# A change to a kernel

A Trainium2 kernel in Tile for eight cores. Each change is traced through the code before it is run; then its result is given, and at the end why.

## The inputs

From the reference program:

~~~python
D_MODEL = 1024
BATCH = 1
SEQ = 512
DEPTH = 1
N_Q_HEADS = 16
N_KV_HEADS = 2
HEAD_DIM = 64
Q_GROUP = N_Q_HEADS // N_KV_HEADS
WINDOW = 128
BLOCK = 128
ATTN_W = N_Q_HEADS * HEAD_DIM
KV_W = N_KV_HEADS * HEAD_DIM
N_BUCKETS = 32
MAX_DISTANCE = 128
LRU_W = D_MODEL
LRU_BLOCKS = 8
LRU_BW = LRU_W // LRU_BLOCKS
CONV_W = 4
LRU_C = 8.0
N_EXPERTS = 16
N_GROUPS = 4
EXPERTS_PER_GROUP = N_EXPERTS // N_GROUPS
TOP_K = 2
EXPERT_FF = 512
ALPHA = (2 * DEPTH) ** 0.25
BETA = (8 * DEPTH) ** -0.25
LN_EPS = 1e-5
IN_SPLITS = (ATTN_W, KV_W, KV_W, LRU_W, LRU_W, D_MODEL, D_MODEL)
IN_W = sum(IN_SPLITS)
kernel_name = "hybrid_swa_rglru_grouped_moe_deepnorm_adaln"
~~~

The reference program's inputs, by name, type and shape, before any split over the cores:

~~~text
x: bfloat16 [1, 512, 1024]
c: bfloat16 [1, 1024]
ada_w: bfloat16 [1, 1024, 6144]
ada_b: bfloat16 [1, 6144]
w_in: bfloat16 [1, 1024, 5376]
attn_sink: bfloat16 [1, 16]
rel_bias: bfloat16 [32, 16]
conv_w: bfloat16 [1, 4, 1024]
conv_b: bfloat16 [1, 1024]
lru_wa: bfloat16 [1, 8, 128, 128]
lru_ba: bfloat16 [1, 1024]
lru_wx: bfloat16 [1, 8, 128, 128]
lru_bx: bfloat16 [1, 1024]
lru_lambda: bfloat16 [1, 1024]
w_out: bfloat16 [1, 1024, 1024]
ln1_g: bfloat16 [1, 1024]
ln1_b: bfloat16 [1, 1024]
router_w: bfloat16 [1024, 16]
router_b: bfloat16 [16]
moe_w_gate: bfloat16 [1, 16, 1024, 512]
moe_w_up: bfloat16 [1, 16, 1024, 512]
moe_w_down: bfloat16 [1, 16, 512, 1024]
ln2_g: bfloat16 [1, 1024]
ln2_b: bfloat16 [1, 1024]
~~~

## The kernel

This version passes the check below.

~~~python
import contextlib
import math
import numpy as np
import ml_dtypes
from concourse import bass, mybir
from concourse.libnrt import ArmIdentity, fabric_of
F32 = mybir.dt.float32
BF = mybir.dt.bfloat16
I32 = mybir.dt.int32
ALU = mybir.AluOpType
AF = mybir.ActivationFunctionType
AX = mybir.AxisListType
ET = mybir.EngineType
ALL = ("core_a", "core_b", "hbm")
GRP = [list(range(8))]
ALPHA = 2.0 ** 0.25
EPS = 1e-5
NB = 32
def input_shard_spec():
    return {
        "c": (None, ALL),
        "ada_w": (None, ALL, None),
        "attn_sink": (None, ALL),
        "rel_bias": (None, ALL),
        "conv_w": (None, None, ALL),
        "conv_b": (None, ALL),
        "lru_wa": (None, ALL, None, None),
        "lru_ba": (None, ALL),
        "lru_wx": (None, ALL, None, None),
        "lru_bx": (None, ALL),
        "lru_lambda": (None, ALL),
        "ln2_g": (None, ALL),
        "ln2_b": (None, ALL),
        "moe_w_gate": (None, "core_a", None, "hbm"),
        "moe_w_up": (None, "core_a", None, "hbm"),
        "moe_w_down": (None, "core_a", "hbm", None),
    }
def _bucket(dist):
    me = NB // 2
    d = np.maximum(dist, 0)
    df = np.maximum(d, 1).astype(np.float32)
    large = me + (np.log(df / me) / math.log(128 / me) * (NB - me)).astype(np.int32)
    large = np.minimum(large, NB - 1)
    return np.where(d < me, d, large).astype(np.int32)
def _consts():
    p = np.arange(128)
    ident = np.eye(128).astype(ml_dtypes.bfloat16)
    anti = ident[::-1]
    tri = (p[:, None] < p[None, :]).astype(ml_dtypes.bfloat16)
    base = np.tile((np.array([0, 511, 512, 1023]) - 256) * np.array([1, -1, 1, -1]), (128, 4))
    sign = np.tile(np.array([1, -1, 1, -1]), (128, 4))
    first = np.tile(np.array([3, 2, 1, 0], dtype=np.int32), (128, 4)).view(np.float32)
    j = np.arange(8)
    pcol = p[:, None] + 128 * j[None, :] - np.where(j < 4, 256, 767)[None, :]
    cf = np.concatenate([base, sign, first, pcol], 1).astype(np.float32)
    oh = np.zeros((128, 128))
    dist = 127 - p
    oh[_bucket(dist), p] = 1
    cb = np.concatenate([anti, tri, cf.view(ml_dtypes.bfloat16)], 1)
    ident = np.concatenate([ident, oh.astype(ml_dtypes.bfloat16)], 1)
    return np.ascontiguousarray(ident), np.ascontiguousarray(cb)
def kernel(tc, ins, outs):
    nc = tc.nc
    V, S, G, T = nc.vector, nc.scalar, nc.gpsimd, nc.tensor
    id_np, cb_np = _consts()
    d_id = nc.inline_tensor(id_np, name="c_id")
    d_cb = nc.inline_tensor(cb_np, name="c_all")
    with contextlib.ExitStack() as st:
        sb = st.enter_context(tc.sbuf_pool(name="sb", bufs=1))
        pm = st.enter_context(tc.psum_pool(name="pm", bufs=4))
        pd = st.enter_context(tc.psum_pool(name="pd", bufs=4))
        dr = st.enter_context(tc.tile_pool(name="dr", bufs=1, space=bass.MemoryType.DRAM))
        st.enter_context(tc.manual_schedule(engines={ET.PE, ET.Activation, ET.DVE, ET.Pool, ET.SP}))
        cnt = [0]
        shared = {"snd2": "snd", "R2": "uT", "oall": "Y", "PT": "adaw", "X": "xs", "ax1": "tr", "z2": "ti",
                  "zg": "th", "zc": "w2"}
        def t(shape, dt=F32, name=None):
            return sb.tile(shape, dt, name=name, tag=shared.get(name, name))
        def pmt(shape=(128, 512), dt=F32):
            cnt[0] += 1
            return pm.tile(list(shape), dt, name=f"pm{cnt[0]}", tag="pm")
        def pdt(shape=(128, 512), dt=F32):
            cnt[0] += 1
            return pd.tile(list(shape), dt, name=f"pd{cnt[0]}", tag="pd")
        def sync_dep(later, earlier):
            tc.add_manual_dep(later.ins, earlier.ins.name,
                              mybir.DependencyInfo(mybir.DependencyClass.Sync, mybir.DependencyReason.DATA), reason="load pacing")
        ident_oh = t([128, 256], BF, "ident")
        ident, oh32 = ident_oh[:, 0:128], ident_oh[0:32, 128:256]
        ccol = t([128, 1], BF, "ccol")
        lamc = t([128, 1], BF, "lamc")
        prow = t([48, 128], BF, "prow")
        prow2 = t([23, 128], BF, "prow2")
        adaw = t([128, 6144], BF, "adaw")
        xs = t([128, 4, 1024], BF, "xs")
        wa = t([128, 128], BF, "wa")
        wx = t([128, 128], BF, "wx")
        rel = t([32, 2], BF, "rel")
        sinkb = t([128, 2], BF, "sinkb")
        cb = t([128, 368], BF, "cb")
        rwb = t([128, 8, 16], BF, "rwb")
        rbb = t([128, 16], BF, "rbb")
        lnr = t([128, 4, 128], BF, "lnr")
        cact = t([128, 4], F32, "cact")
        zerow = t([128, 512], BF, "zerow")
        maa = t([128, 8, 16], F32, "maa")
        V.memset(cact[:], 0.0)
        S.activation(cact[:, 3:4], cact[:, 3:4], AF.Tanh)
        for a in range(2):
            nc.sync.dma_start(out=adaw[:, 1024 * a:1024 * a + 1024], in_=ins["ada_w"][0, :, 1024 * a:1024 * a + 1024])
        S.dma_start(out=ccol[:], in_=ins["c"][:, :].rearrange("o p -> p o"))
        S.dma_start(out=prow[0:48, :], in_=ins["ada_b"][:, :].rearrange("o (r p) -> (o r) p", p=128))
        S.dma_start(out=ident_oh[:], in_=d_id[:, :])
        V.memset(zerow[:], 0.0)
        first = contextlib.ExitStack()
        cc1 = first.enter_context(tc.collective(replica_groups=GRP, shared_outs=[maa[:]], sems=1))
        nc.sync.dma_start(out=lamc[:], in_=ins["lru_lambda"][:, :].rearrange("o p -> p o"))
        pieces = (range(0, 2), range(2, 3), range(3, 4))
        def xload(r):
            return nc.sync.dma_start(out=xs[:, r[0]:r[-1] + 1, :], in_=ins["x"][0, 128 * r[0]:128 * r[-1] + 128, :].rearrange("(a p) f -> p a f", p=128))
        xload(pieces[0])
        xload(pieces[1])
        nc.sync.dma_start(out=prow2[22:23, :], in_=ins["lru_bx"][:, :])
        pid = nc.sync.partition_id()
        quad = pid // 4
        G.dma_start(out=rel[:], in_=ins["rel_bias"][:, :])
        G.dma_start(out=prow2[16:20, :], in_=ins["conv_w"][0, :, :])
        G.dma_start(out=prow2[20:21, :], in_=ins["conv_b"][:, :])
        G.dma_start(out=prow2[21:22, :], in_=ins["lru_ba"][:, :])
        anti = cb[:, 0:128]
        tri = cb[:, 128:256]
        cf = cb[:, 256:368].bitcast(F32)
        base4 = cf[:, 0:16]
        sign4 = cf[:, 16:32]
        first4 = cb[:, 256:368].bitcast(I32)[:, 32:48]
        pcol = cf[:, 48:56]
        onesb = t([128, 128], BF, "onesb")
        qz = t([128, 2, 512], BF, "qz")
        vz = t([128, 4, 2, 128], BF, "vz")
        lxp = t([128, 515], BF, "lxp")
        erow = t([2, 384], BF, "erow")
        onesf = t([128, 128], F32, "onesf")
        V.memset(erow[:], -1e30)
        V.memset(onesb[:], 1.0)
        V.memset(onesf[:], 1.0)
        V.memset(lxp[:, 0:3], 0.0)
        warm0 = pmt()
        def heat(n, dst):
            for i in range(n):
                T.matmul(dst[:], zerow[:, 0:128], zerow[:], start=True, stop=True)
        pidT = T.partition_id()
        heat(5, warm0)
        V.memset(vz[:], 0.0)
        V.memset(qz[64:128, :, :], 0.0)
        S.activation(cact[:, 0:1], ccol[:], AF.Tanh, scale=0.5)
        V.tensor_scalar(cact[:, 1:2], cact[:, 0:1], 0.5, 0.5, ALU.mult, ALU.add)
        V.tensor_tensor(cact[:, 2:3], cact[:, 1:2], ccol[:], ALU.mult)
        chl = t([128, 2], BF, "chl")
        V.tensor_copy(chl[:, 0:1], cact[:, 2:3])
        V.tensor_tensor(chl[:, 1:2], cact[:, 2:3], chl[:, 0:1], ALU.subtract)
        mod = t([128, 48], F32, "mod")
        def mod_part(lo, hi, nm):
            n = hi - lo
            ps = pmt([128, n, 2])
            for j in range(n):
                mm = T.matmul(ps[:, j, :], adaw[:, 128 * (lo + j):128 * (lo + j + 1)], chl[:], start=True, stop=True)
            part = t([128, n], F32, "mp" + nm)
            return part, V.tensor_reduce(part[:], ps[:, :, :], AX.X, ALU.add), mm
        px = [pdt([128, 2, 512], BF) for _ in range(4)]
        def xtrans(h):
            for k in range(8):
                for a in pieces[h]:
                    T.transpose(px[k // 2][:, k % 2, 128 * a:128 * a + 128], xs[:, a, 128 * k:128 * k + 128], ident)
        part1, red1, mm1 = mod_part(0, 16, "a")
        sp = t([128, 4], F32, "sp")
        V.tensor_scalar(sp[:, 0:1], lamc[:], -1.0, 0.0, ALU.mult, ALU.max)
        V.scalar_tensor_tensor(sp[:, 1:2], lamc[:], 0.0, sp[:, 0:1], ALU.max, ALU.add)
        S.activation(sp[:, 2:3], sp[:, 1:2], AF.Exp, scale=-1.0)
        S.activation(sp[:, 2:3], sp[:, 2:3], AF.Ln, bias=1.0)
        S.activation(cact[:, 3:4], cact[:, 3:4], AF.Tanh)
        inc1 = cc1.remote_dma_broadcast_einops(maa[:], part1[:], remote_sem=cc1.sems[0], repeat="R p f -> S p R f")
        cc1.wait_inc(cc1.sems[0], inc1, acquire=[maa[:]])
        first.close()
        ma2 = t([128, 8, 32], F32, "mab")
        second = contextlib.ExitStack()
        cc2 = second.enter_context(tc.collective(replica_groups=GRP, shared_outs=[ma2[:]], sems=1))
        heat(3, warm0)
        pp = pmt([128, 48], BF)
        T.transpose(pp[:, :], prow[:, :], ident[0:48, 0:48])
        adab = t([128, 48], F32, "adab")
        V.tensor_copy(adab[:], pp[:, :])
        pe_ = pmt([2, 128])
        T.matmul(pe_[:, :], rel[:], oh32, start=True, stop=True)
        V.tensor_copy(erow[:, 128:256], pe_[:, :])
        e_d = dr.tile([2, 384], BF, name="e_d")
        G.dma_start(out=e_d[:, :], in_=erow[:])
        xtrans(0)
        win = ins["w_in"]
        def wload(name, off, width=128, w=None):
            w = t([128, 8, width], BF, name) if w is None else w
            i = nc.sync.dma_start(out=w[:, :, :], in_=win[0, :, bass.ds(off, width)].rearrange("(k p) f -> p k f", p=128))
            return w, i
        sync_dep(xload(pieces[2]), mm1)
        w_lx = [t([128, 4, 128], BF, f"w_lx{h}") for h in range(2)]
        for h in range(2):
            i_x = nc.sync.dma_start(out=w_lx[h][:], in_=win[0, 512 * h:512 * h + 512, bass.ds(pid * 128 + 1280, 128)].rearrange("(k p) f -> p k f", p=128))
            sync_dep(i_x, red1)
        nc.sync.dma_start(out=prow2[0:8, :], in_=ins["ln1_g"][:, :].rearrange("o (r p) -> (o r) p", p=128))
        nc.sync.dma_start(out=prow2[8:16, :], in_=ins["ln1_b"][:, :].rearrange("o (r p) -> (o r) p", p=128))
        w_q, _ = wload("w_q", pid * 128)
        w_kv = t([128, 8, 128], BF, "w_kv")
        wload("", 1024 + quad * 64, 64, w_kv[:, :, 0:64])
        wload("", 1152 + quad * 64, 64, w_kv[:, :, 64:128])
        w_lg, _ = wload("w_lg", 2304 + pid * 128)
        Bt = t([128, 2, 256], BF, "Bt")
        row = e_d[0:1, 0:256]
        nc.sync.dma_start(out=Bt[:], in_=bass.AP(row.tensor, row.offset, [[1, 128], [384, 2], [1, 256]]))
        nc.sync.dma_start(out=adaw[:, 2048:6144], in_=ins["ada_w"][0, :, 2048:6144])
        w_gb, _ = wload("w_gb", 4352 + pid * 128)
        w_ga, _ = wload("w_ga", 3328 + pid * 128)
        wor = t([128, 1024], BF, "worr")
        nc.sync.dma_start(out=wor[:], in_=ins["w_out"][0, bass.ds(pid * 128, 128), :])
        half = (pid // 2) % 2
        wg = t([128, 4, 8, 256], BF, "wg")
        wu = t([128, 4, 8, 256], BF, "wu")
        wd = t([128, 4, 2, 1024], BF, "wd")
        todo = [(w, g, i) for i in range(2) for w in "gud" for g in (1, 0)]
        heavy = []
        def load_experts(n, after=None):
            for m in range(n):
                w, g, i = todo.pop(0)
                e = bass.ds(half * 2 + (4 * g + i), 1)
                if w == "d":
                    d = nc.sync.dma_start(out=wd[:, 2 * g + i], in_=ins["moe_w_down"][0, e, :, :].rearrange("o (f p) d -> p (o f) d", p=128))
                else:
                    dst, nm = (wg, "moe_w_gate") if w == "g" else (wu, "moe_w_up")
                    d = nc.sync.dma_start(out=dst[:, 2 * g + i], in_=ins[nm][0, e, :, :].rearrange("o (k p) f -> p (o k) f", p=128))
                if len(heavy) >= 3:
                    sync_dep(d, heavy[-3])
                if after is not None and m < 3:
                    sync_dep(d, after)
                heavy.append(d)
        G.dma_start(out=cb[:], in_=d_cb[:, :])
        G.dma_start(out=sinkb[:], in_=ins["attn_sink"][0, :].partition_broadcast(128))
        G.dma_start(out=wa[:], in_=ins["lru_wa"][0, 0, :, :])
        G.dma_start(out=wx[:], in_=ins["lru_wx"][0, 0, :, :])
        pidG = G.partition_id()
        G.dma_start(out=rwb[:], in_=ins["router_w"][:, :].rearrange("(r p) e -> p r e", p=128))
        G.dma_start(out=rbb[:], in_=ins["router_b"][:].partition_broadcast(128))
        iota = t([128, 512], BF, "iota")
        G.iota(iota[:], pattern=[[1, 512]], base=-256, channel_multiplier=0, allow_small_or_imprecise_dtypes=True)
        axn = t([128, 4, 128], F32, "axn")
        G.tensor_scalar(axn[:], xs[:, :, bass.ds(pidG * 128, 128)], ALPHA, 0.0, ALU.mult, ALU.add)
        xtrans(1)
        xtrans(2)
        V.tensor_reduce(mod[:, 0:16], maa[:].rearrange("p r f -> p f r"), AX.X, ALU.add)
        V.tensor_tensor(mod[:, 0:16], mod[:, 0:16], adab[:, 0:16], ALU.add)
        sc1 = t([128, 8], F32, "sc1")
        V.tensor_scalar(sc1[:], mod[:, 8:16], 1.0, None, ALU.add)
        uT = t([128, 8, 512], BF, "uT")
        for k in range(8):
            src = px[k // 2][:, k % 2, :]
            if k in (2, 3, 6):
                S.activation(uT[:, k, :], src, AF.Identity, bias=mod[:, k:k + 1], scale=sc1[:, k:k + 1])
            else:
                V.tensor_scalar(uT[:, k, :], src, sc1[:, k:k + 1], mod[:, k:k + 1], ALU.mult, ALU.add)
        def proj(w):
            ps = pdt()
            for k in range(8):
                T.matmul(ps[:, :], w[:, k, :], uT[:, k, :], start=(k == 0), stop=(k == 7))
            return ps
        p_lx = pdt()
        for k in range(8):
            T.matmul(p_lx[:, :], w_lx[k // 4][:, k % 4, :], uT[:, k, :], start=(k == 0), stop=(k == 7))
        S.copy(lxp[:, 3:515], p_lx[:, :])
        pp2 = pmt([128, 23], BF)
        T.transpose(pp2[:, :], prow2[:, :], ident[0:23, 0:23])
        pc = t([128, 23], F32, "pc")
        V.tensor_copy(pc[:], pp2[:, :])
        cvw, cvb, ln1g, ln1b = pc[:, 16:20], pc[:, 20:21], pc[:, 0:8], pc[:, 8:16]
        hba = t([128, 2], F32, "hba")
        V.tensor_scalar(hba[:], pc[:, 21:23], 0.5, None, ALU.mult)
        xcf = t([128, 512], F32, "xcf")
        xc = t([128, 512], BF, "xc")
        V.tensor_scalar(xcf[:], lxp[:, 0:512], cvw[:, 0:1], cvb, ALU.mult, ALU.add)
        for j in range(1, 4):
            V.scalar_tensor_tensor(xc[:] if j == 3 else xcf[:], lxp[:, j:j + 512], cvw[:, j:j + 1], xcf[:], ALU.mult, ALU.add)
        p_q = proj(w_q)
        S.mul(qz[0:64, 0, :], p_q[0:64, :], 0.125)
        S.mul(qz[0:64, 1, :], p_q[64:128, :], 0.125)
        identf = t([128, 128], F32, "identf")
        S.copy(identf[:], ident)
        V.tensor_tensor(sp[:, 3:4], sp[:, 0:1], sp[:, 2:3], ALU.add)
        k2 = t([128, 1], F32, "k2")
        V.tensor_scalar(k2[:], sp[:, 3:4], -4.0, None, ALU.mult)
        nk2 = t([128, 1], F32, "nk2")
        V.tensor_scalar(nk2[:], sp[:, 3:4], 2.0, None, ALU.mult)
        V.tensor_copy(Bt[:, :, 0], sinkb[:])
        p_kv = pdt()
        p_ri = [pdt(), pdt()]
        for k in range(8):
            T.matmul(p_kv[:, :], w_kv[:, k, :], uT[:, k, :], start=(k == 0), stop=(k == 7))
            if k in (4, 5):
                T.matmul(p_ri[k - 4][:, :], (wa, wx)[k - 4][:], xc[:], start=True, stop=True)
        tr = t([128, 512], F32, "tr")
        S.activation(tr[:], p_ri[0][:, :], AF.Tanh, bias=hba[:, 0:1], scale=0.5)
        th = t([128, 512], F32, "th")
        S.activation(th[:], tr[:], AF.Tanh, bias=nk2[:], scale=nk2[:])
        ti = t([128, 512], F32, "ti")
        S.activation(ti[:], p_ri[1][:, :], AF.Tanh, bias=hba[:, 1:2], scale=0.5)
        aa = t([128, 512], F32, "aa")
        S.activation(aa[:], tr[:], AF.Exp, bias=k2[:], scale=k2[:])
        kT = t([128, 512], BF, "kT")
        V.tensor_copy(kT[:], p_kv[:, :])
        hs = t([128, 512], BF, "hs")
        w2 = t([128, 512], F32, "w2")
        negm = t([128, 4, 2], F32, "negm")
        sums = t([128, 4, 2], F32, "sums")
        den = t([128, 4, 2], F32, "den")
        pr = t([128, 4, 2, 256], BF, "pr")
        ptT = t([128, 4, 4, 128], BF, "ptT")
        dgn = t([128, 4, 2, 128], BF, "dgn")
        def span(n):
            return (128, 0) if n == 0 else (256, 128 * (n - 1))
        def logits(n):
            w, ks = span(n)
            o = 1 if n == 0 else 0
            pl = pmt([128, 2, w + o])
            for h in range(2):
                if o:
                    T.matmul(pl[:, h, 0:1], anti, Bt[:, h, 0:1], start=True, stop=True, skip_group_check=True)
                T.matmul(pl[:, h, o:], anti, Bt[:, h, 256 - w:256], start=not o, stop=False, skip_group_check=True)
                T.matmul(pl[:, h, 1:], qz[:, h, 128 * n:128 * n + 128], kT[:, ks + 1 - o:ks + w], start=False, stop=True, skip_group_check=True)
            V.tensor_reduce(negm[:, n, :], pl[:, :, :], AX.X, ALU.max, negate=True)
            return pl
        def exps(n, pl):
            w = span(n)[0] + (n == 0)
            for h in range(2):
                S.activation(pr[:, n, h, 0:w], pl[:, h, :], AF.Exp, bias=negm[:, n, h:h + 1], accum_out=sums[:, n, h:h + 1])
        p_v = pdt([128, 4, 64], BF)
        p_lg = pdt()
        def proj_lg(r):
            for k in r:
                T.matmul(p_lg[:, :], w_lg[:, k, :], uT[:, k, :], start=(k == 0), stop=(k == 7))
        proj_lg(range(0, 4))
        for n in range(4):
            exps(n, logits(n))
        for a in range(4):
            T.transpose(p_v[:, a, :], kT[64:128, 128 * a:128 * a + 128], ident[64:128, 64:128])
        part2, red2, _ = mod_part(16, 48, "b")
        w_o = t([128, 8, 128], BF, "w_o")
        i_o = nc.sync.dma_start(out=w_o[:], in_=ins["w_out"][0, :, bass.ds(pid * 128, 128)].rearrange("(k p) f -> p k f", p=128))
        sync_dep(i_o, red2)
        load_experts(3, after=red2)
        inc2 = cc2.remote_dma_broadcast_einops(ma2[:], part2[:], remote_sem=cc2.sems[0], repeat="R p f -> S p R f")
        cc2.wait_inc(cc2.sems[0], inc2, acquire=[ma2[:]])
        second.close()
        proj_lg(range(4, 8))
        V.scalar_tensor_tensor(w2[:], ti[:], 1.0, xc[:], ALU.add, ALU.mult)
        V.reciprocal(den[:], sums[:])
        G.memset(pr[:, 1:4, :, 0], 0.0)
        for n in range(4):
            for h in range(2):
                if n >= 2:
                    G.tensor_scalar(dgn[:, n, h, :], ident, den[:, n, h:h + 1], 0.0, ALU.mult, ALU.add)
                else:
                    V.tensor_scalar(dgn[:, n, h, :], ident, den[:, n, h:h + 1], None, ALU.mult)
        V.scalar_tensor_tensor(w2[:], aa[:], 1.0, w2[:], ALU.add, ALU.mult)
        for h in range(2):
            V.tensor_copy(vz[:, :, h, 64 * h:64 * h + 64], p_v[:, :, :])
        Ee = t([128, 512], F32, "Ee")
        S.activation(Ee[:], th[:], AF.Sqrt, scale=0.25)
        for i in range(2):
            h = slice(256 * i, 256 * i + 256)
            (G if i else V).tensor_tensor(w2[:, h], w2[:, h], Ee[:, h], ALU.mult)
            V.tensor_tensor_scan(out=hs[:, h], data0=aa[:, h], data1=w2[:, h], initial=hs[:, 255:256] if i else 0.0, op0=ALU.mult, op1=ALU.add)
        Y = t([128, 8, 512], BF, "Y")
        lall = t([128, 8, 68], F32, "lall")
        zall = t([128, 8, 4], F32, "zall")
        third = contextlib.ExitStack()
        cc = third.enter_context(tc.collective(replica_groups=GRP, shared_outs=[Y[:], lall[:], zall[:]], sems=4))
        p_gb = proj(w_gb)
        V.tensor_reduce(mod[:, 16:48], ma2[:].rearrange("p r f -> p f r"), AX.X, ALU.add)
        V.tensor_tensor(mod[:, 16:48], mod[:, 16:48], adab[:, 16:48], ALU.add)
        for n in range(4):
            nh = span(n)[0] // 128
            pt = pmt([128, 4, 128])
            for h in range(2):
                for b in range(nh):
                    T.matmul(pt[:, 2 * h + b, :], pr[:, n, h, 128 * b + (n == 0):128 * b + 128 + (n == 0)], dgn[:, n, h, :], start=True, stop=True)
            src, dst = (pt[:, :, :], ptT[:, n]) if nh == 2 else (pt[:, 0::2, :], ptT[:, n, 0::2, :])
            if n % 2:
                S.copy(dst, src)
            else:
                V.tensor_copy(dst, src)
        lg = t([128, 512], BF, "lg")
        S.activation(lg[:], p_lg[:, :], AF.Gelu_apprx_tanh)
        gb = t([128, 512], BF, "gb")
        S.activation(gb[:], p_gb[:, :], AF.Tanh, scale=0.5)
        p_ga = proj(w_ga)
        ga = t([128, 512], BF, "ga")
        S.activation(ga[:], p_ga[:, :], AF.Tanh, scale=0.5)
        hg1 = t([128, 8], F32, "hg1")
        G.tensor_scalar(hg1[:], mod[:, 16:24], 0.5, 0.0, ALU.mult, ALU.add)
        own = t([128, 3], F32, "own")
        og2 = t([128, 1], F32, "og2")
        mask = t([128, 2, 16], F32, "mask")
        g2row = t([128, 128], F32, "g2row")
        sel = t([128, 8, 2, 16], BF, "sel")
        G.tensor_copy(own[:, 0:1], hg1[:, bass.ds(pidG, 1)])
        sAB = t([128, 2, 8], F32, "sAB")
        s21 = t([128, 8], F32, "s21")
        G.tensor_scalar(s21[:], mod[:, 32:40], 1.0, 1.0, ALU.add, ALU.mult)
        W1 = t([128, 8, 17], F32, "W1")
        G.memset(W1[:, :, 16:17], 1.0)
        G.tensor_tensor(sAB[:, 0, :], s21[:], ln1g, ALU.mult)
        G.tensor_tensor(W1[:, :, 0:16], rwb[:], sAB[:, 0, :].unsqueeze(2).to_broadcast([128, 8, 16]), ALU.mult)
        W1g = t([128, 8, 17], F32, "W1g")
        G.tensor_tensor(W1g[:], W1[:], hg1[:].unsqueeze(2).to_broadcast([128, 8, 17]), ALU.mult)
        W1p = t([128, 8, 2, 17], BF, "W1p")
        G.tensor_copy(W1p[:, :, 0, :], W1g[:])
        G.tensor_tensor(W1p[:, :, 1, :], W1g[:], W1p[:, :, 0, :], ALU.subtract)
        yaT = [pmt([128, 256]) for _ in range(2)]
        for n in range(4):
            w, ks = span(n)
            nh = w // 128
            for h in range(2):
                for b in range(nh):
                    T.matmul(yaT[n // 2][:, 128 * (n % 2):128 * (n % 2) + 128], vz[:, ks // 128 + b, h, :], ptT[:, n, 2 * h + b, :],
                             start=(h == 0 and b == 0), stop=(h == 1 and b == nh - 1))
        V.tensor_tensor(lg[:], hs[:], lg[:], ALU.mult)
        V.scalar_tensor_tensor(gb[:], gb[:], 1.0, lg[:], ALU.add, ALU.mult)
        p_g = pdt([128, 128])
        T.matmul(p_g[:, :], own[:, 0:1].to_broadcast([128, 128]), identf[:], start=True, stop=True)
        g1row = t([128, 128], F32, "g1row")
        S.copy(g1row[:], p_g[:, :])
        woT = t([128, 8, 128], BF, "woT")
        pws = []
        for r in range(2):
            pw = pdt([128, 4, 128], BF)
            for i in range(4):
                T.transpose(pw[:, i, :], wor[:, 512 * r + 128 * i:512 * r + 128 * i + 128], ident)
            pws.append(pw)
        pxo = pdt([128, 4, 128], BF)
        for a in range(4):
            T.transpose(pxo[:, a, :], xs[:, a, bass.ds(pidT * 128, 128)], ident)
        for r in range(2):
            S.copy(woT[:, 4 * r:4 * r + 4, :], pws[r][:, :, :])
        xTo = t([128, 4, 128], BF, "xTo")
        S.copy(xTo[:], pxo[:, :, :])
        y2 = t([128, 512], BF, "y2")
        if True:
            incy = []
            for i in range(2):
                h = slice(256 * i, 256 * i + 256)
                V.scalar_tensor_tensor(ga[:, h], ga[:, h], 1.0, yaT[i][:], ALU.add, ALU.mult)
                iy2 = V.tensor_tensor(y2[:, h], gb[:, h], ga[:, h], ALU.add)
                incy.append(cc.remote_dma_broadcast_einops(Y[:, :, h], y2[:, h], remote_sem=cc.sems[i], repeat="R p f -> S p R f"))
            aw = t([128, 17], F32, "aw")
            G.tensor_scalar(aw[:], W1[:, bass.ds(pidG, 1), :].rearrange("p o e -> p (o e)"), ALPHA, 0.0, ALU.mult, ALU.add)
            awp = t([128, 2, 17], BF, "awp")
            G.tensor_copy(awp[:, 0, :], aw[:])
            G.tensor_tensor(awp[:, 1, :], aw[:], awp[:, 0, :], ALU.subtract)
            gu = [pmt() for _ in range(4)]
            p_R = pdt([128, 17])
            for r in range(8):
                for i in range(2):
                    T.matmul(p_R[:, :], woT[:, r, :], W1p[:, r, i, :], start=(r == 0 and i == 0), stop=(r == 7 and i == 1))
            Rp = t([128, 2, 17], BF, "Rp")
            S.copy(Rp[:, 0, :], p_R[:, :])
            for h in range(2):
                V.tensor_tensor(w_o[:, 4 * h:4 * h + 4, :], w_o[:, 4 * h:4 * h + 4, :], g1row[:].unsqueeze(1).to_broadcast([128, 4, 128]), ALU.mult)
                if h == 0:
                    V.tensor_tensor(Rp[:, 1, :], p_R[:, :], Rp[:, 0, :], ALU.subtract)
            S.preload_act_table_set("natural_log_exp_and_others")
            p_l = pdt([128, 4, 17])
            heat(1, gu[0])
            zn = []
            def add_x(a):
                zn.append(pdt([128, 128]))
                T.matmul(zn[a][:, :], identf[:], axn[:, a, :], start=True, stop=False, skip_group_check=True)
            for a in range(3):
                add_x(a)
            for a in range(4):
                for i in range(2):
                    T.matmul(p_l[:, a, :], xTo[:, a, :], awp[:, i, :], start=(i == 0), stop=False, skip_group_check=True)
                for i in range(2):
                    T.matmul(p_l[:, a, :], y2[:, 128 * a:128 * a + 128], Rp[:, i, :], start=False, stop=(i == 1), skip_group_check=True)
            lpart = t([128, 68], F32, "lpart")
            V.tensor_copy(lpart[:], p_l[:, :, :].rearrange("p a f -> p (a f)"))
            incl = cc.remote_dma_broadcast_einops(lall[:], lpart[:], remote_sem=cc.sems[2], repeat="R p f -> S p R f")
            for i in range(2):
                cc.wait_inc(cc.sems[i], incy[i], acquire=[Y[:, :, 256 * i:256 * i + 256]])
            G.tensor_tensor(sAB[:, 1, :], s21[:], ln1b, ALU.mult)
            G.tensor_tensor(sAB[:, 1, :], sAB[:, 1, :], mod[:, 24:32], ALU.add)
            WB = t([128, 8, 16], F32, "WB")
            G.tensor_tensor(WB[:], rwb[:], sAB[:, 1, :].unsqueeze(2).to_broadcast([128, 8, 16]), ALU.mult)
            G.tensor_copy(og2[:], mod[:, bass.ds(pidG + 40, 1)])
            G.tensor_copy(own[:, 1:3], sAB[:, :, bass.ds(pidG, 1)].rearrange("p a o -> p (a o)"))
            sA, sB = own[:, 1:2], own[:, 2:3]
            csum = t([128, 32], F32, "csum")
            V.tensor_reduce(csum[:, 0:16], W1[:, :, 0:16].rearrange("p r e -> p e r"), AX.X, ALU.add)
            V.tensor_reduce(csum[:, 16:32], WB[:].rearrange("p r e -> p e r"), AX.X, ALU.add)
            zss = t([128, 4], F32, "zss")
            jk = t([128, 128], F32, "jk")
            for a in range(4):
                if a == 2:
                    add_x(3)
                for k in range(8):
                    T.matmul(zn[a][:, :], Y[:, k, 128 * a:128 * a + 128], w_o[:, k, :], start=False, stop=(k == 7), skip_group_check=True)
                if a == 3:
                    p_c = gu[3][:, 0:32]
                    T.matmul(p_c, onesf[:], csum[:], start=True, stop=True)
                izs = S.activation(jk[:], zn[a][:, :], AF.Square, accum_out=zss[:, a:a + 1])
            incz = cc.remote_dma_broadcast_einops(zall[:], zss[:], remote_sem=cc.sems[3], repeat="R p f -> S p R f")
            cc.wait_inc(cc.sems[2], incl, acquire=[lall[:]])
            cc.wait_inc(cc.sems[3], incz, acquire=[zall[:]])
        third.close()
        load_experts(5, after=izs)
        heat(14, gu[1])
        red = t([128, 4, 17], F32, "red")
        V.tensor_reduce(red[:].rearrange("p a f -> p (a f)"), lall[:].rearrange("p r f -> p f r"), AX.X, ALU.add)
        nmu = t([128, 4], F32, "nmu")
        V.tensor_scalar(nmu[:], red[:, :, 16], -1.0 / 1024, None, ALU.mult)
        c12 = t([128, 32], F32, "c12")
        V.tensor_copy(c12[:, 0:16], p_c[:, 0:16])
        V.tensor_tensor(c12[:, 16:32], p_c[:, 16:32], rbb[:], ALU.add)
        mu2 = t([128, 4], F32, "mu2")
        V.tensor_tensor(mu2[:], nmu[:], nmu[:], ALU.mult)
        V.tensor_scalar(mu2[:], mu2[:], -EPS, None, ALU.add)
        L = t([128, 4, 16], F32, "L")
        for a in range(4):
            V.scalar_tensor_tensor(L[:, a, :], c12[:, 0:16], nmu[:, a:a + 1], red[:, a, 0:16], ALU.mult, ALU.add)
        gs_ = [128, 4, 4]
        ve = t([128, 4], F32, "ve")
        V.tensor_reduce(ve[:], zall[:].rearrange("p r f -> p f r"), AX.X, ALU.add)
        V.scalar_tensor_tensor(ve[:], ve[:], 1.0 / 1024, mu2[:], ALU.mult, ALU.subtract)
        V.tensor_scalar(ve[:], ve[:], EPS, None, ALU.max)
        rstd = t([128, 4], F32, "rstd")
        S.activation(rstd[:], ve[:], AF.Ln)
        S.activation(rstd[:], rstd[:], AF.Exp, scale=-0.5)
        heat(5, gu[2])
        iL = V.tensor_tensor(L[:], L[:], rstd[:].unsqueeze(2).to_broadcast([128, 4, 16]), ALU.mult)
        ntb = t([128, 4], F32, "ntb")
        V.tensor_tensor(ntb[:], nmu[:], rstd[:], ALU.mult)
        V.tensor_tensor(L[:], L[:], c12[:, 16:32].unsqueeze(1).to_broadcast([128, 4, 16]), ALU.add)
        Lg = L[:].rearrange("p a (g e) -> p (a g) e", g=4)
        hi = t([128, 16, 2], F32, "hi")
        V.tensor_tensor(hi[:], Lg[:, :, 0::2], Lg[:, :, 1::2], ALU.max)
        lo = t([128, 16, 2], F32, "lo")
        V.tensor_tensor(lo[:], Lg[:, :, 0::2], Lg[:, :, 1::2], ALU.min)
        m12 = t([128, 4, 2, 4], F32, "m12")
        h3, l3 = hi[:].rearrange("p (a g) i -> p a g i", a=4), lo[:].rearrange("p (a g) i -> p a g i", a=4)
        V.tensor_tensor(m12[:, :, 0, :], h3[:, :, :, 0], h3[:, :, :, 1], ALU.max)
        V.tensor_tensor(m12[:, :, 1, :], h3[:, :, :, 0], h3[:, :, :, 1], ALU.min)
        l2 = t([128, 4, 4], F32, "l2")
        V.tensor_tensor(l2[:], l3[:, :, :, 0], l3[:, :, :, 1], ALU.max)
        mx = t([128, 4], F32, "mx")
        V.tensor_reduce(mx[:], m12[:, :, 0, :], AX.X, ALU.max)
        V.tensor_tensor(m12[:, :, 1, :], m12[:, :, 1, :], l2[:], ALU.max)
        m12f = m12[:].rearrange("p a i g -> p a (i g)")
        imx = V.tensor_tensor(m12f, m12f, mx[:].unsqueeze(2).to_broadcast([128, 4, 8]), ALU.subtract)
        V.tensor_tensor(L[:], L[:], mx[:].unsqueeze(2).to_broadcast([128, 4, 16]), ALU.subtract)
        em = t([128, 4, 2, 4], F32, "em")
        S.activation(em[:].rearrange("p a i g -> p (a i g)"), m12[:].rearrange("p a i g -> p (a i g)"), AF.Exp)
        ex = t([128, 16, 4], F32, "ex")
        S.activation(ex[:].rearrange("p g e -> p (g e)"), L[:].rearrange("p a e -> p (a e)"), AF.Exp)
        tn = t([128, 4, 128], BF, "tn")
        for a in (2, 1, 3, 0):
            S.activation(tn[:, a, :], zn[a][:, :], AF.Identity, bias=ntb[:, a:a + 1], scale=rstd[:, a:a + 1])
        gs = t(gs_, F32, "gs")
        V.tensor_tensor(gs[:], em[:, :, 0, :], em[:, :, 1, :], ALU.add)
        gi = t(gs_, I32, "gi")
        V.scalar_tensor_tensor(gi[:], gs[:].bitcast(I32), -4, first4.rearrange("p (a g) -> p a g", a=4), ALU.bitwise_and, ALU.bitwise_or)
        rgs = t([128, 16], F32, "rgs")
        V.reciprocal(rgs[:], gs[:].rearrange("p a g -> p (a g)"))
        gf = gi[:].bitcast(F32)
        gm = t([128, 4], F32, "gm")
        V.tensor_reduce(gm[:], gf, AX.X, ALU.max)
        gr = ex[:].rearrange("p (a g) e -> p a g e", a=4)
        ge = t([128, 16, 4], F32, "ge")
        g4 = ge[:].rearrange("p (a g) e -> p a g e", a=4)
        V.tensor_tensor(g4, gr, em[:, :, 1, :].unsqueeze(3).to_broadcast([128, 4, 4, 4]), ALU.is_ge)
        ohg = t(gs_, BF, "ohg")
        V.tensor_tensor(ohg[:], gf, gm[:].unsqueeze(2).to_broadcast(gs_), ALU.is_equal)
        dn = [pdt() for _ in range(4)]
        p_rk, p_cn = dn[2][:, 0:16], dn[2][:, 16:20]
        T.matmul(p_rk, tri, ohg[:].rearrange("p a g -> p (a g)"), start=True, stop=False, skip_group_check=True)
        for a in range(3):
            T.matmul(dn[2][:, 4 * a + 4:16].rearrange("p (b g) -> p b g", g=4), onesb[:],
                     ohg[:, a:a + 1, :].to_broadcast([128, 3 - a, 4]), start=False, stop=(a == 2), skip_group_check=True)
        jk4 = t(gs_, F32, "jk4")
        V.tensor_tensor(jk4[:], ohg[:], base4.rearrange("p (a g) -> p a g", a=4), ALU.mult)
        ohs = t(gs_, F32, "ohs")
        V.tensor_tensor(ohs[:], ohg[:], sign4.rearrange("p (a g) -> p a g", a=4), ALU.mult)
        off = t([128, 4], F32, "off")
        V.tensor_reduce(off[:], jk4[:], AX.X, ALU.add)
        G.tensor_tensor(ge[:], ge[:], ex[:], ALU.mult)
        G.tensor_tensor(rgs[:], rgs[:], ohg[:].rearrange("p a g -> p (a g)"), ALU.mult)
        G.tensor_tensor(ge[:], ge[:], rgs[:].unsqueeze(2).to_broadcast([128, 16, 4]), ALU.mult)
        e2 = t([128, 4, 2, 4], F32, "e2")
        G.tensor_tensor(e2[:], g4[:, :, 0:2, :], g4[:, :, 2:4, :], ALU.add)
        einb = t([128, 16], BF, "einb")
        G.tensor_tensor(einb[:].rearrange("p (a e) -> p a e", a=4), e2[:, :, 0, :], e2[:, :, 1, :], ALU.add)
        pos = t([128, 4], F32, "pos")
        for a in range(4):
            V.scalar_tensor_tensor(jk4[:, a, :], p_rk[:, 4 * a:4 * a + 4], off[:, a:a + 1], ohs[:, a, :], ALU.add, ALU.mult, accum_out=pos[:, a:a + 1])
        P = t([128, 4, 2, 512], BF, "P")
        pab = t([128, 512], BF, "pab")
        S.activation(pab[:], iota[:], AF.Abs, bias=pos[:, 3:4], scale=-1.0)
        S.activation(P[:, 3, 0, :], pab[:], AF.Relu, bias=1.0, scale=-1.0)
        for a in range(4):
            V.tensor_scalar(P[:, a, 1, :], iota[:], pos[:, a:a + 1], -512.0, ALU.subtract, ALU.is_equal)
        for a in range(3):
            V.tensor_scalar(P[:, a, 0, :], iota[:], pos[:, a:a + 1], None, ALU.is_equal)
        snd = t([128, 8, 512], BF, "snd")
        X = t([128, 8, 512], BF, "X")
        with tc.collective(replica_groups=GRP, shared_outs=[X[:]], sems=1) as cc:
            (sx,) = cc.sems
            for q, banks, w in ((1, (dn[1], dn[3]), 256), (0, (dn[0], gu[0]), 192)):
                lo, hi = slice(0, w), slice(w, 512)
                for m, a in enumerate(range(4) if q else (3, 0, 1, 2)):
                    for pq, h in zip(banks, (lo, hi)):
                        T.matmul(pq[:, h], tn[:, a, :], P[:, a, q, h], start=(m == 0), stop=(m == 3))
                S.activation(snd[:, 4 * q:4 * q + 4, lo], banks[0][:, lo].unsqueeze(1).to_broadcast([128, 4, w]), AF.Identity, bias=sB, scale=sA)
                V.tensor_scalar(snd[:, 4 * q, hi], banks[1][:, hi], sA, sB, ALU.mult, ALU.add)
                isn = V.tensor_copy(snd[:, 4 * q + 1:4 * q + 4, hi], snd[:, 4 * q:4 * q + 1, hi].to_broadcast([128, 3, 512 - w]))
            for a in range(4):
                T.matmul(p_cn, onesb[:], ohg[:, a, :], start=(a == 0), stop=(a == 3))
            incx = cc.remote_dma_broadcast_einops(X[:], snd[:], remote_sem=sx, rearrange="R p S f -> S p R f")
            cc.wait_inc(sx, incx, acquire=[X[:]])
            p_dg = dn[2][:, 128:256]
            T.matmul(p_dg, og2[:].to_broadcast([128, 128]), identf[:], start=True, stop=True, skip_group_check=True)
        sync_dep(nc.sync.dma_start(out=lnr[:, 2, :], in_=ins["ln2_g"][0, :].partition_broadcast(128)), isn)
        sync_dep(nc.sync.dma_start(out=lnr[:, 3, :], in_=ins["ln2_b"][0, :].partition_broadcast(128)), isn)
        sync_dep(nc.sync.dma_start(out=lnr[:, 0, :], in_=ins["ln1_g"][0, bass.ds(pid * 128, 128)].partition_broadcast(128)), isn)
        sync_dep(nc.sync.dma_start(out=lnr[:, 1, :], in_=ins["ln1_b"][0, bass.ds(pid * 128, 128)].partition_broadcast(128)), isn)
        load_experts(len(todo), after=isn)
        ci = t([128, 4], I32, "ci")
        V.tensor_scalar(ci[:], p_cn, 1.0, None, ALU.max)
        cwb = t([128, 2, 512], BF, "cwb")
        half_T = (pidT // 2) % 2
        for i in range(2):
            pw = (dn[1], dn[3])[i]
            for a in range(4):
                T.matmul(pw[:, :], einb[:, bass.ds(half_T * 2 + (4 * a + i), 1)].to_broadcast([128, 128]),
                         P[:, a, bass.ds(pidT // 4, 1), :].rearrange("p o f -> p (o f)"), start=(a == 0), stop=(a == 3))
            (S.copy if i % 2 else V.tensor_copy)(cwb[:, i, :], pw[:, :])
        V.tensor_reduce(mask[:], identf[:].rearrange("p (q r i) -> p q i r", q=2, r=4), AX.X, ALU.add)
        S.copy(g2row[:], p_dg)
        for q in range(2):
            G.tensor_tensor(sel[:, :, q, :], mask[:, q:q + 1, :].to_broadcast([128, 8, 16]), g2row[:].rearrange("p (i c) -> p c i", c=8), ALU.mult)
        heat(1, dn[2])
        heat(1, dn[0])
        pb = gu[3][:].rearrange("p (a f) -> p a f", a=4)
        for a in range(4):
            T.matmul(pb[:, a, :], pos[:, a:a + 1].to_broadcast([128, 128]), identf[:], start=True, stop=True)
        posr = t([128, 2, 512], BF, "posr")
        V.tensor_scalar(posr[:, 0, :], gu[3][:], 0.0, None, ALU.add)
        V.tensor_scalar(posr[:, 1, :], gu[3][:], -511.0, None, ALU.add)
        _, n = nc.values_load_multi_w_load_instructions(
            ci[0:1, bass.ds((pidT // 4) * 2, 2)], engines=[ET.PE], min_val=1, max_val=512,
            skip_runtime_bounds_check_because="counts of 512 tokens, at least 1")
        r0, r1 = T.shape_register(0), T.shape_register(1)
        T.move_shape([r0, r1], [[(1, n[0])], [(-1, n[1])]])
        heat(3, gu[0])
        sg = t([128, 2, 512], BF, "sg")
        S.activation(sg[:, 0, 0:128], zerow[:, 0:128], AF.Silu)
        hh = t([128, 4, 512], BF, "hh")
        snd2 = t([128, 8, 512], BF, "snd2")
        def gpair(out, w, rhs, grp, start, stop):
            if grp:
                T.matmul(out[:, 511::-1].shape_from_register(r1), w, rhs[:, 511::-1].shape_from_register(r1),
                         start=start, stop=stop, skip_group_check=True)
            else:
                T.matmul(out[:].shape_from_register(r0), w, rhs.shape_from_register(r0),
                         start=start, stop=stop, skip_group_check=True)
        def gateup(e):
            for i, wt in ((0, wg), (1, wu)):
                b = gu[2 * (e % 2) + i]
                for grp in (1, 0):
                    for k in range(8):
                        gpair(b, wt[:, 2 * grp + e // 2, k, 128 * (e % 2):128 * (e % 2) + 128], X[:, k, :], grp, grp == 1 and k == 0, grp == 0 and k == 7)
            s_ = sg[:, e % 2, :]
            S.activation(s_, gu[2 * (e % 2)][:], AF.Silu)
            V.tensor_tensor(s_, s_, cwb[:, e // 2, :], ALU.mult)
            V.tensor_tensor(hh[:, e, :], s_, gu[2 * (e % 2) + 1][:], ALU.mult)
        def down(e, j, b):
            for grp in (1, 0):
                gpair(b, wd[:, 2 * grp + e // 2, e % 2, j::8], hh[:, e, :], grp, e == 0 and grp == 1, e == 3 and grp == 0)
        def evac(j, b):
            if j % 2:
                V.tensor_copy(snd2[:, j, :], b[:])
            else:
                S.copy(snd2[:, j, :], b[:])
        gateup(0)
        gateup(1)
        PT = t([128, 8, 512], BF, "PT")
        for j in range(4):
            V.tensor_scalar(PT[:, j, :], posr[:, j // 4, :], pcol[:, j:j + 1], None, ALU.is_equal)
        for j in range(4):
            down(0, j, dn[j])
        gateup(2)
        for j in range(4, 8):
            V.tensor_scalar(PT[:, j, :], posr[:, j // 4, :], pcol[:, j:j + 1], None, ALU.is_equal)
        for j in range(4):
            down(1, j, dn[j])
        ax1 = t([128, 4, 128], F32, "ax1")
        G.tensor_tensor(ax1[:], tn[:], lnr[:, 0:1, :].to_broadcast([128, 4, 128]), ALU.mult)
        G.tensor_tensor(ax1[:], ax1[:], lnr[:, 1:2, :].to_broadcast([128, 4, 128]), ALU.add)
        G.tensor_scalar(ax1[:], ax1[:], ALPHA, 0.0, ALU.mult, ALU.add)
        gateup(3)
        R2 = t([128, 8, 512], BF, "R2")
        fsl = t([128, 2, 4, 2, 4, 16], BF, "fsl")
        with tc.collective(replica_groups=GRP, shared_outs=[R2[:]], sems=2) as cc:
            def combine(h):
                return cc.remote_dma_broadcast_einops(R2[:, 4 * h:4 * h + 4, :], snd2[:, 4 * h:4 * h + 4, :], remote_sem=cc.sems[h],
                                                      rearrange="R (S i) c f -> S (R i) c f", sizes={"i": 16})
            for j in range(4):
                down(2, j, dn[j])
            for e in range(3):
                down(e, 4, gu[0])
            for j in range(4):
                down(3, j, dn[j])
                evac(j, dn[j])
            inca = combine(0)
            for e in range(3):
                down(e, 5, gu[1])
            for j in range(2):
                down(3, 4 + j, gu[j])
                evac(4 + j, gu[j])
            for j in range(2, 4):
                for e in range(4):
                    down(e, 4 + j, gu[j])
                evac(4 + j, gu[j])
            incb = combine(1)
            cc.wait_inc(cc.sems[0], inca, acquire=[R2[:, 0:4, :]])
            cc.wait_inc(cc.sems[1], incb, acquire=[R2[:, 4:8, :]])
        po = [pdt([128, 128]) for _ in range(4)]
        def unsort(h):
            for i2 in range(2):
                pf = pmt([128, 2, 4, 2, 16])
                for i in range(2):
                    for c in range(4):
                        T.matmul(pf[:, i, c, :, :], R2[:, 4 * h + c, 256 * i2 + 128 * i:256 * i2 + 128 * i + 128], sel[:, 4 * h + c, :, :], start=True, stop=True)
                for q in range(2):
                    (V.tensor_copy if i2 else S.copy)(fsl[:, q, 2 * i2:2 * i2 + 2, h, :, :], pf[:, :, :, q, :])
        def unperm(h, parts, a_):
            for a in a_:
                for i2, q in parts:
                    for i in range(2):
                        T.matmul(po[a][:].rearrange("p (i h c) -> p h i c", h=2, c=4)[:, h], PT[:, 4 * q + 2 * i2 + i, 128 * a:128 * a + 128],
                                 fsl[:, q, 2 * i2 + i, h, :, :].rearrange("p c i -> p i c"),
                                 start=(i2 == q == i == 0), stop=(i2 == q == i == 1), skip_group_check=True)
        S.preload_act_table_set("natural_log_exp_and_others")
        warm1 = pmt()
        heat(6, warm1)
        unsort(0)
        heat(1, warm1)
        A, B, C, D = (0, 0), (0, 1), (1, 0), (1, 1)
        unperm(0, (A,), range(4))
        unperm(0, (B, C, D), range(0, 3))
        unsort(1)
        unperm(0, (B, C, D), range(3, 4))
        unperm(1, (A,), range(4))
        unperm(1, (B,), range(4))
        unperm(1, (C, D), range(4))
        z2 = t([128, 4, 128], F32, "z2")
        st2 = t([128, 2, 4], F32, "st2")
        sall = t([128, 8, 8], F32, "sall")
        zg = t([128, 4, 128], F32, "zg")
        jk2 = t([128, 128], F32, "jk2")
        sr = t([128, 8], F32, "sr")
        v2 = t([128, 4], F32, "v2")
        rs2 = t([128, 4], F32, "rs2")
        ns = t([128, 4], F32, "ns")
        with tc.collective(replica_groups=GRP, shared_outs=[sall[:]], sems=1) as cc:
            (s,) = cc.sems
            for a in range(4):
                V.scalar_tensor_tensor(z2[:, a, :], po[a][:], 1.0, ax1[:, a, :], ALU.mult, ALU.add, accum_out=st2[:, 0, a:a + 1])
                if a < 3:
                    S.activation(jk[:], z2[:, a, :], AF.Square, accum_out=st2[:, 1, a:a + 1])
            V.scalar_tensor_tensor(jk2[:], z2[:, 3, :], 1.0, z2[:, 3, :], ALU.mult, ALU.mult, accum_out=st2[:, 1, 3:4])
            inc = cc.remote_dma_broadcast_einops(sall[:], st2[:].rearrange("p a b -> p (a b)"), remote_sem=s, repeat="R p f -> S p R f")
            cc.wait_inc(s, inc, acquire=[sall[:]])
        oall = t([128, 4, 8, 128], BF, "oall")
        zc = t([128, 4, 128], F32, "zc")
        with tc.collective(replica_groups=GRP, shared_outs=[oall[:]], sems=8) as cc:
            V.tensor_tensor(zg[:], z2[:], lnr[:, 2:3, :].to_broadcast([128, 4, 128]), ALU.mult)
            V.tensor_reduce(sr[:], sall[:].rearrange("p r f -> p f r"), AX.X, ALU.add)
            V.scalar_tensor_tensor(v2[:], sr[:, 0:4], 2.0 ** -20, sr[:, 0:4], ALU.mult, ALU.mult)
            V.scalar_tensor_tensor(v2[:], sr[:, 4:8], 1.0 / 1024, v2[:], ALU.mult, ALU.subtract)
            V.tensor_scalar(v2[:], v2[:], 0.0, EPS, ALU.max, ALU.add)
            S.activation(rs2[:], v2[:], AF.Ln)
            S.activation(rs2[:], rs2[:], AF.Exp, scale=-0.5)
            V.tensor_scalar(ns[:], sr[:, 0:4], -1.0 / 1024, None, ALU.mult)
            def center(a):
                V.scalar_tensor_tensor(zc[:, a, :], lnr[:, 2, :], ns[:, a:a + 1], zg[:, a, :], ALU.mult, ALU.add)
            for a in (0, 2):
                center(a)
                center(a + 1)
                for b in (a, a + 1):
                    V.scalar_tensor_tensor(oall[:, b, 0, :], zc[:, b, :], rs2[:, b:b + 1], lnr[:, 3, :], ALU.mult, ALU.add)
            fabric = fabric_of("TRN2")
            for arm in tc.SwitchCoreId(engines=[ET.Pool, ET.Activation, ET.SP], n=128):
                chip = [ArmIdentity(arm - arm % 8 + i, n=128) for i in range(8)]
                (dst,) = [i.pa for i in chip if i.logical % 8 == 0]
                me, r = arm.pa, arm.logical % 8
                reach = fabric.reachable_engines(me.rid, me.se_id, dst.rid, dst.se_id)
                lanes = [i for i in range(16) if reach >> i & 1][:8]
                mask = sum(1 << i for i in lanes)
                for a in range(4 if r else 0):
                    cc.remote_dma(oall[:, a, r, :], oall[:, a, 0, :], remote_sem=cc.sems[2 * a + r // 4], pid=dst.pnc, routing_id=dst.rid, dma_engine_mask=mask)
                if r == 0:
                    cc.wait_entry_barrier(synchronizes=[])
                    for i in range(8):
                        cc.wait_inc(cc.sems[i], 32 if i % 2 else 24, acquire=[oall[:, i // 2, 4 * (i % 2):4 * (i % 2) + 4]])
                    for i in (0, 2, 1, 4, 3, 6, 5, 7):
                        a, o = i // 2, i % 2
                        (nc.sync if o else nc.scalar).dma_start(out=outs[0][0, 128 * a:128 * a + 128, 512 * o:512 * o + 512],
                                                                in_=oall[:, a, 4 * o:4 * o + 4].rearrange("p r f -> p (r f)"))
~~~

## The check

Each version is built for the chip and then run in the instruction-level simulator with its race detector on. The run must end, and the outputs must be finite and agree with the reference within bounds. A version can fail by a data race, a semaphore race, a deadlock, NaN or inf, wrong values, a read of memory that it has not written, or a refusal by the build. The simulator fills memory that was never written with NaN and refuses most reads of bytes that still belong to an earlier tile. Tile gives a tile its slot at its first write; tiles of one tag take their slots in the order in which the code first writes them, while other ready work may be reordered; a deadlock over slots is found when the kernel is built.

## Change 1, to the kernel above

~~~diff
--- before.py
+++ after.py
@@ -650,8 +650,6 @@
         S.copy(g2row[:], p_dg)
         for q in range(2):
             G.tensor_tensor(sel[:, :, q, :], mask[:, q:q + 1, :].to_broadcast([128, 8, 16]), g2row[:].rearrange("p (i c) -> p c i", c=8), ALU.mult)
-        heat(1, dn[2])
-        heat(1, dn[0])
         pb = gu[3][:].rearrange("p (a f) -> p a f", a=4)
         for a in range(4):
             T.matmul(pb[:, a, :], pos[:, a:a + 1].to_broadcast([128, 128]), identf[:], start=True, stop=True)
@@ -663,7 +661,8 @@
             skip_runtime_bounds_check_because="counts of 512 tokens, at least 1")
         r0, r1 = T.shape_register(0), T.shape_register(1)
         T.move_shape([r0, r1], [[(1, n[0])], [(-1, n[1])]])
-        heat(3, gu[0])
+        for b in (dn[0], gu[0], gu[0], gu[0], dn[2]):
+            heat(1, b)
         sg = t([128, 2, 512], BF, "sg")
         S.activation(sg[:, 0, 0:128], zerow[:, 0:128], AF.Silu)
         hh = t([128, 4, 512], BF, "hh")
~~~

### Trace

1. Hunk 1 removes `heat(1, dn[2])` and `heat(1, dn[0])` from in front of the `pb` matmuls. Each was one TensorE matmul of zeros over a whole 512-column bank. Hunk 2 replaces `heat(3, gu[0])`, which followed `T.move_shape`, with a loop giving one zero matmul to `dn[0]`, three to `gu[0]` and one to `dn[2]`. The count stays at five. No tile, tag, semaphore or shape is new; only the TensorE position of two matmuls moves, and a Python name `b` is bound.

2. Are the zero writes only warm-up? `gpair` writes `n[0]` columns from the left and `n[1]` from the right. Groups 0 and 1 share one 512-column row, and groups 2 and 3 share another, so with 200 and 150 tokens columns 200 to 361 of a bank get no gate, up or down product. `S.activation(s_, gu[2 * (e % 2)][:], AF.Silu)` and `evac` read all 512. Each bank therefore needs an earlier full write.

3. Full writers before those reads: `gu[1]` has `heat(14, gu[1])`, `gu[2]` has `heat(5, gu[2])`, `gu[3]` has four 128-column `pb` matmuls. `dn[1]` and `dn[3]` have the `pw` matmuls over `pw[:, :]`. `gu[0]`, `dn[0]` and `dn[2]` depend on the moved lines: `dn[0]` otherwise has only columns 0:192 from the `(dn[0], gu[0])` pass, and `dn[2]` only 0:20 and 128:256. All three still receive a 512-column write before `gateup(0)` and the first `down(0, j, dn[j])`, so the middle columns stay finite zeros.

4. Does the later `dn[2]` write destroy live data? Its live columns are `p_rk` 0:16, `p_cn` 16:20 and `p_dg` 128:256. Readers are the four `pos` instructions, `V.tensor_scalar(ci[:], p_cn, ...)` and `S.copy(g2row[:], p_dg)`. All precede both the old and the new place in the code, and Tile makes the matmul wait on VectorE and ScalarE as a write after read. Nothing later reads `p_rk`, `p_cn` or `p_dg`.

5. Likewise for `dn[0]` and `gu[0]`: last readers are the `S.activation(snd...)` on `banks[0]` and the `V.tensor_scalar(snd[:, 4 * q, hi], banks[1]...)` at q=0. Both precede the loop in code, and the tracked dependencies cover them.

6. Could a removed wait have been protecting something else? The old `heat(1, dn[2])` held TensorE until `g2row` was copied. The next instructions, the `pb` matmuls, write `gu[3]` and read `pos` and `identf`. The earlier readers of `gu[3]` are the two `c12` instructions on `p_c`, which have their own dependency on the matmul. The register load reads `ci`, and its VectorE producer is tracked by the same means. Each instruction is given waits for its own accesses, so no order hung on the moved line alone.

7. Is a cycle possible under the fixed engine order? TensorE now runs `pb`, register load, `move_shape`, five zero matmuls, `gateup(0)`. The load needs `ci`, which VectorE issues before `cwb`, `mask` and `posr`; `ci` reads only `p_cn`. The `dn[2]` zero needs `g2row` on ScalarE, which needs `p_dg` and the earlier `cwb[:, 1]` copy of `dn[3]`; all those matmuls are issued earlier on TensorE. No producer stands behind its consumer.

8. Do the shape registers bend the static matmuls? `heat` uses `dst[:]` with no `shape_from_register`; only `gpair` calls it.

9. Accumulation bits: the Trainium skill's PSUM page says a `first_mm` matmul clears the bits of its bank and quadrants, not data. In `gateup(0)`, grp 1 with k=0 starts `gu[0]`, and grp 0 then overwrites where bits are clear. In `down`, e=0 grp 1 does so for `dn[0]` and `dn[2]`. The zero matmuls come before those starts, with no group open in these banks, so no partial sum is cut off.

10. Bank collisions: while the zeros are written, VectorE may read `gu[3]` for `posr`, a different bank. Matmuls complete in program order, so zero then product into `gu[0]` is ordered.

11. Name `b`: `gateup` binds its own, `down` and `evac` take it as a parameter, and later loops rebind it. `heat` has a local `n`, leaving the pair `n[0]`, `n[1]` intact, already consumed by `move_shape` anyway.

12. No fault was found. The riskiest new access is the late zero write of `dn[2]`, closed by `S.copy(g2row[:], p_dg)` and the `ci` read standing before it and by `down(0, 2, dn[2])` standing after it. The forecast is a pass.

Verdict before the run: it passes the check (chance of passing: 96 in 100).

### Result

The version passed the check.

## Why change 1 passed

A near version read memory that it had not written, or went out of bounds:

~~~text
concourse.bass_interp.WorkerFailure: Worker process crashed during simulation: 1 (exit code 1), 2 (exit code 1), 3 (exit code 1), 4 (exit code 1), 5 (exit code 1), 6 (exit code 1), 7 (exit code 1), 8 (exit code 1)
Worker 1 raised RuntimeError: Attempt to read data for psum tensor pd44_805 (id: 44) accessed memory that's potentially conflicting with
- pd16_375 (line 84, id: 16)
- pd31_580 (line 84, id: 31)
~~~

From that version to this one:

~~~diff
--- before.py
+++ after.py
@@ -662,5 +662,6 @@
         r0, r1 = T.shape_register(0), T.shape_register(1)
         T.move_shape([r0, r1], [[(1, n[0])], [(-1, n[1])]])
-        heat(5, gu[0])
+        for b in (dn[0], gu[0], gu[0], gu[0], dn[2]):
+            heat(1, b)
         sg = t([128, 2, 512], BF, "sg")
         S.activation(sg[:, 0, 0:128], zerow[:, 0:128], AF.Silu)
~~~

Each group pair writes `n[0]` columns from the left of a bank and `n[1]` from the right, but `S.copy(snd2[:, j, :], b[:])` and `V.tensor_copy(snd2[:, j, :], b[:])` read all 512. The code therefore needs a full-width write of each bank first.

`dn[0]` otherwise gets only columns 0:192 from the permutation pass. `dn[2]` otherwise gets only 0:20 and 128:256. The loop `for b in (dn[0], gu[0], gu[0], gu[0], dn[2])` gives both a zero matmul over 512 columns, after their last earlier readers and before the first `down`.

The near version had `heat(5, gu[0])` there. Its message names `pd44`; counting `pmt` and `pdt` calls, that is `dn[0]`. `pd16` is `p_lg` (a full bank) and `pd31` is `pws[0]` (1024 bytes), so the unwritten columns still belonged to them. Apart from the `snd` activation on `banks[0][:, lo]`, which stays in the written columns 0:192, the one instruction in the code that reads `dn[0]` is the copy in `evac(0, dn[0])`. `dn[2]` lacked the same cover, but the run stopped at `pd44`.

The deciding rule, that most reads of bytes still belonging to an earlier tile are refused, comes from the stated check and the message.

On a chip. No chip run of this version is shown, and a pass in the simulator leaves that open.

The trace in hindsight. The forecast was right. Steps 2 and 3 decided it: full-bank reads, partial writes, and a 512-column write before `down`.

Step 3 is false where it says "`gu[0]`, `dn[0]` and `dn[2]` depend on the moved lines". `gu[0]` does not: `heat(1, gu[0])` before the `p_l` matmuls already writes all 512 of its columns, and the near version gave it five more. Only `dn[0]` and `dn[2]` depend on them.

The pass settles for the simulator the doubts of steps 4 to 7 about live data, lost waits and a cycle. The near run confirms the need for the `dn[0]` cover; the one for `dn[2]` alone was not run.

To carry over. When warm-up matmuls are moved or retargeted in a kernel with runtime-sized matmul outputs, check for each bank that is read whole whether one of them was its only full-width write, and that it still falls after the old readers and before the first partial product.
